# A change to a kernel

A Trainium2 kernel in raw Bass. Each change is traced through the code before it is run; then its result is given, and at the end why.

## The inputs

From the reference program:

~~~python
D_MODEL = 1024
BATCH = 1
SEQ = 2048
DEPTH = 1
DEC_BATCH = 1
DEC_SEQ = 512
PAST_LEN = 128
GRID_W = 64
ATT_HEADS = 8
ATT_HEAD_DIM = 64
D_ATT = ATT_HEADS * ATT_HEAD_DIM
WIN_ROWS = 8
WIN_COLS = 16
SSM_HEADS = 8
SSM_HEAD_DIM = 64
D_SSM = SSM_HEADS * SSM_HEAD_DIM
SSM_GROUPS = 2
D_STATE = 128
D_CONV = 5
CHUNK = 128
D_MIX = D_ATT + D_SSM
CONV_CH = D_SSM + 2 * SSM_GROUPS * D_STATE
D_IN_PROJ = 3 * D_ATT + D_SSM + CONV_CH + 2 * SSM_HEADS
D_FF = ((8 * D_MODEL + 3 * 256 - 1) // (3 * 256)) * 256
EPS = 1e-6
kernel_name = 'hymba_natten_ssd_encoder'
_drawn_inputs = setup_inputs
def setup_inputs(seed: int = 0) -> dict:
    key = jax.random.key(seed)
    ks = jax.random.split(key, 24)
    f32 = jnp.float32
    L = DEPTH
    def nrm(k, shape, scale):
        return jax.random.normal(k, shape, f32) * scale
    def gain(k, shape):
        return 1.0 + 0.05 * jax.random.normal(k, shape, f32)
    def dt_bias(k):
        u = jax.random.uniform(k, (L, SSM_HEADS), f32)
        dt = jnp.exp(u * (math.log(0.1) - math.log(0.001)) + math.log(0.001))
        return dt + jnp.log(-jnp.expm1(-dt))
    return {
        'x_prompt': jax.random.normal(ks[0], (BATCH, SEQ, D_MODEL), f32),
        'x_sample': jax.random.normal(ks[1], (DEC_BATCH, DEC_SEQ, D_MODEL), f32),
        'norm1_w': gain(ks[2], (L, D_MODEL)),
        'w_in': nrm(ks[3], (L, D_MODEL, D_IN_PROJ), D_MODEL ** -0.5),
        'q_norm_w': gain(ks[4], (L, ATT_HEAD_DIM)),
        'k_norm_w': gain(ks[5], (L, ATT_HEAD_DIM)),
        'rpb': nrm(ks[6], (L, ATT_HEADS, 2 * WIN_ROWS - 1, 2 * WIN_COLS - 1), 0.1),
        'conv_w': nrm(ks[7], (L, D_CONV, CONV_CH), D_CONV ** -0.5),
        'conv_b': nrm(ks[8], (L, CONV_CH), 0.01),
        'dt_bias_f': dt_bias(ks[9]),
        'dt_bias_b': dt_bias(ks[10]),
        'A_log_f': jnp.log(jax.random.uniform(ks[11], (L, SSM_HEADS), f32, 1.0, 16.0)),
        'A_log_b': jnp.log(jax.random.uniform(ks[12], (L, SSM_HEADS), f32, 1.0, 16.0)),
        'D_skip': gain(ks[13], (L, SSM_HEADS)),
        'ssm_norm_w': gain(ks[14], (L, D_SSM)),
        'w_out': nrm(ks[15], (L, D_MIX, D_MODEL), D_MIX ** -0.5),
        'norm2_w': gain(ks[16], (L, D_MODEL)),
        'w_gate': nrm(ks[17], (L, D_MODEL, D_FF), D_MODEL ** -0.5),
        'w_up': nrm(ks[18], (L, D_MODEL, D_FF), D_MODEL ** -0.5),
        'w_down': nrm(ks[19], (L, D_FF, D_MODEL), D_FF ** -0.5),
    }
def setup_inputs(seed=0):
    import zlib
    import numpy as np
    out = dict(_drawn_inputs(seed))
    spreads = {}
    factors = {'q_norm_w': 8.0, 'k_norm_w': 8.0, 'rpb': 6.425, 'conv_b': 6.035, 'D_skip': 6.128}
    for name, (base, spread) in spreads.items():
        noise = np.random.default_rng([zlib.crc32(name.encode()), seed]).standard_normal(out[name].shape)
        drawn = base * np.exp(spread * noise) if base else spread * noise
        out[name] = __import__('jax').numpy.asarray(drawn.astype(out[name].dtype))
    for name, factor in factors.items():
        out[name] = (out[name] * factor).astype(out[name].dtype)
    return out
~~~

## The kernel

This version passes the check below. Parts that the changes do not touch are left out, as marked.

~~~python
from contextlib import ExitStack, contextmanager
import concourse.bass as bass
from concourse import mybir
ALU = mybir.AluOpType
ACT = mybir.ActivationFunctionType
AX_X = mybir.AxisListType.X
F32 = mybir.dt.float32
F32R = mybir.dt.float32r
BF16 = mybir.dt.bfloat16
P = 128
D_MODEL = 1024
D_FF = 2816
TB = 512
SEQ, DEC_SEQ = 2048, 512
T = SEQ + DEC_SEQ
NTB = T // TB
KD = D_MODEL // P
KF = D_FF // P
TT = TB // P
HEADS = 8
HEAD = 64
# ... lines 22 to 31 left out
PR, PC = 4 + 2 * WIN_ROWS - 1 + 4, 16 + 2 * WIN_COLS - 1 + 16
# ... lines 33 to 36 left out
FP = KF // 2
PAIR_TILES = [(q, q + 4) for q in range(4)] + [(q + 4, q + 8) for q in range(4, 8)] + [(q + 8, q + 10) for q in (8, 9)]
# ... lines 39 to 43 left out
    def sem(name):
        held.append(nc.alloc_semaphore(prefix + name))
        return held[-1]
# ... lines 47 to 49 left out
def split_products(pe, out, w_hi, w_lo, x_hi, x_lo, first, last, resumed=False):
# ... lines 51 to 53 left out
def in_proj_phase(nc, x, w_in, cols, qk_w, bias_pad, copies, ident_dram, w_ffn, w_down, q_s, k_s, v_s, z_s, dtT, xbcT, xcT,
# ... lines 55 to 60 left out
    LAST = D_IN_PROJ - P
    KH = KD // 2
    KX = CONV_CH // P
    HALO = D_CONV // 2
    CB = 4
    LAST_CONVS = (3, 3, 2, 2, 3, 1, 2, 0)
    OPS = 7
    with ExitStack() as ctx:
        def sb(name, shape, dt=F32):
            return ctx.enter_context(nc.sbuf_tensor("i_" + name, shape, dt))
        sem = ctx.enter_context(phase_semaphores(nc, "i_"))
        def some(name, n):
            return [sem(f"{name}{i}") for i in range(n)]
        ident = sb("ident", [P, P])
        par_cols = sb("cols", [P, KD, 8])
# ... lines 76 to 166 left out
        def convs(tb, s, conv):
            if isinstance(tb, int) and tb == NTB - 1:
                both = [(tb - 1, j) for j in range(KX)] + [(tb, j) for j in range(KX)]
                behind = [sum(LAST_CONVS[:max(0, n - 4)]) for n in (s, s + 1)]
# ... lines 171 to 176 left out
        def _(sp):
# ... lines 178 to 183 left out
            def load_slot(tb, s):
# ... lines 185 to 187 left out
                if s < 4:
                    dst = raw[:, par].rearrange("p (k c) -> p k c", k=KD)
                    src = w_src[:, :, XBC0 + 2 * P * s:XBC0 + 2 * P * (s + 1)]
                else:
                    c0, k0 = COL[s - s % 2], KH * (s % 2)
                    dst = raw[:, par].rearrange("p (k c) -> p k c", k=KH)
                    src = w_src[:, k0:k0 + KH, c0:c0 + TB]
# ... lines 195 to 224 left out
            def store(tb, s, conv):
                if s < 4:
                    for ft in (2 * s, 2 * s + 1):
                        u, w = ft % 4, tb * USES + ft // 4
                        sp.wait_ge(ev_ready[u], w + 1)
                        sp.dma_start(xbcT[ft * P:(ft + 1) * P, bass.ds(xbc_col(tb), TB)], ev[:, u]) \
                          .then_inc(ev_stored[u], 16)
                if s == 3:
                    sp.wait_ge(dt_loaded, 32)
                    sp.wait_ge(dt_ev_ready, tb + 1)
                    sp.dma_start(dtT[:, bass.ds(tb * TB, TB)], dt_ev[P - 2 * HEADS:P]).then_inc(dt_stored, 16)
                if s % 2 and s > 4:
                    store_rows(tb, s, {5: z_s, 7: v_s, 9: q_s, 11: k_s}[s])
# ... lines 238 to 261 left out
        def _(act):
# ... lines 263 to 270 left out
            def x_squares(tb, u):
                act.wait_ge(x_loaded[u], 16 * (tb + 1))
                act.wait_ge(x_sq_done, TT * tb + u)
                act.activation(junk[:], x_t[:, u], ACT.Square, accum_out=x_ss[:, u:u + 1]).then_inc(x_sq_done, 1)
            def make_rstd(tb):
                act.preload_act_table_set(LOG_EXP)
                act.wait_ge(x_sq_done, TT * (tb + 1))
                act.activation(x_ln[:], x_ss[:], ACT.Ln, scale=1.0 / D_MODEL, bias=eps[:]).then_inc(x_ln_done, 1)
                act.wait_ge(x_ln_done, tb)
                act.wait_ge(xn_done, TT * tb)
                act.activation(x_rstd[:], x_ln[:], ACT.Exp, scale=-0.5).then_inc(x_rstd_done, 1)
            def first_rstd(u):
# ... lines 283 to 285 left out
                act.activation(junk[:], x_t[:, u], ACT.Square, accum_out=x_ss[:, col]).then_inc(x_sq_done, 1)
# ... lines 287 to 290 left out
                act.activation(x_rstd[:, col], x_ln[:, col], ACT.Exp, scale=-0.5).then_inc(first_rstd_done, 1)
            def h_high(tb, u):
                tok = slice(u * P, (u + 1) * P)
                act.wait_ge(h_f_done, TT * tb + u + 1)
                act.copy(h_hi[:, :, tok], h_f[:, :, tok]).then_inc(h_hi_done, 1)
# ... lines 296 to 312 left out
            def head_rstd(tb, s, u):
                m = tb * 2 + (s - 9) // 2
                act.wait_ge(ss_done[u], m + 1)
                act.activation(ss_ln[:, u], ss[:, u], ACT.Ln, scale=1.0 / HEAD, bias=eps[:]).then_inc(ln_done[u], 1)
                act.wait_ge(ln_done[u], m + 1)
                act.activation(rstd[:, u], ss_ln[:, u], ACT.Exp, scale=-0.5).then_inc(rstd_done[u], 1)
            def token_block(tb, more, conv):
                for s in range(SLOTS):
                    if s + 1 < SLOTS or more:
                        split_slot(tb, s + 1)
                    if s < 4:
                        for ft in (2 * s, 2 * s + 1):
# ... lines 325 to 327 left out
                            act.copy(ev[:, u], acc[:, u]).then_inc(ev_ready[u], 1)
                    if s == 3:
                        act.wait_ge(dt_ready, tb + 1)
                        act.wait_ge(dt_stored, 16 * tb)
                        act.copy(dt_ev[96:P], ps_dt[96:P]).then_inc(dt_ev_ready, 1)
# ... lines 333 to 373 left out
            act.copy(dt_hi[:], dt_raw[:]).then_inc(dt_hi_done, 1)
            blocks(act, token_block)
        @block.vector
        def _(dve):
# ... lines 378 to 382 left out
            def scale_x(tb, u):
# ... lines 384 to 387 left out
                dve.tensor_scalar(x_t[:, u], x_t[:, u], x_rstd[:, u:u + 1], None, ALU.mult).then_inc(xn_done, 1)
            def gain_h(tb, u):
                dve.wait_ge(h_turned, TT * tb + u + 1)
                dve.wait_ge(h_lo_done, TT * tb)
                dve.tensor_tensor(h_f[:, :, u * P:(u + 1) * P], turn_bank(tb, u),
                                  par_cols[:, :, 0:1].broadcast_to([P, KD, P]), ALU.mult).then_inc(h_f_done, 1)
# ... lines 394 to 475 left out
        def _(pool):
# ... lines 477 to 499 left out
            def make_ops(n):
                buf = n % 2
                pool.wait_ge(ops_loaded[buf], 32 * (n // 2 + 1))
                first, second, third, fourth = (ops[:, buf, q] for q in range(4, 8))
                if n < 2 * FP:
                    a21, a11, a12, a22 = (ops[:, buf, q] for q in range(4))
                    pool.tensor_tensor(first, a21, a22, ALU.add).then_inc(ops_made, 1)
                    pool.tensor_tensor(third, a11, a21, ALU.subtract).then_inc(ops_made, 1)
                    pool.wait_ge(ops_made, 4 * n + 1)
                    pool.tensor_tensor(second, first, a11, ALU.subtract).then_inc(ops_made, 1)
                    pool.wait_ge(ops_made, 4 * n + 3)
                    pool.tensor_tensor(fourth, a12, second, ALU.subtract).then_inc(ops_made, 1)
                else:
                    b11, b12, b21, b22 = (ops[:, buf, q] for q in range(4))
                    pool.tensor_tensor(first, b12, b11, ALU.subtract).then_inc(ops_made, 1)
                    pool.tensor_tensor(third, b22, b12, ALU.subtract).then_inc(ops_made, 1)
                    pool.wait_ge(ops_made, 4 * n + 1)
                    pool.tensor_tensor(second, b22, first, ALU.subtract).then_inc(ops_made, 1)
# ... lines 518 to 520 left out
                dst = w_ops[n // 2, n % 2] if n < 2 * FP else wd_ops[n - 2 * FP]
                pool.dma_start(dst, ops[:, buf, 4:8]).then_inc(ops_stored[buf], 16)
# ... lines 523 to 552 left out
        def _(pe):
# ... lines 554 to 562 left out
            def token_block(tb, more, conv):
                pe.wait_ge(h_lo_done, TT * (tb + 1))
                for s in range(SLOTS):
                    par = s % 2
                    pe.wait_ge(slot_lo_done[par], tb * (SLOTS // 2) + s // 2 + 1)
                    if s < 4:
                        hi = w_hi[:, par].rearrange("p (k c) -> p k c", k=KD)
                        lo = w_lo[:, par].rearrange("p (k c) -> p k c", k=KD)
                        for half in range(2):
# ... lines 572 to 574 left out
                            for k in range(KD):
                                last = split_products(pe, acc[:, u], hi[:, k, c], lo[:, k, c], h_hi[:, k], h_lo[:, k],
# ... lines 577 to 585 left out
                    if s >= 4:
                        kh = s % 2
                        hi = w_hi[:, par].rearrange("p (k c) -> p k c", k=KH)
                        lo = w_lo[:, par].rearrange("p (k c) -> p k c", k=KH)
                        for u in range(TT):
                            tok = slice(u * P, (u + 1) * P)
                            if kh == 0:
                                pe.wait_ge(ev_ready[u], tb * USES + USE[s])
                            for k in range(KH):
                                last = split_products(pe, acc[:, u], h_hi[:, kh * KH + k, tok], h_lo[:, kh * KH + k, tok],
                                                      hi[:, k], lo[:, k], kh + k == 0, kh * KH + k == KD - 1)
# ... lines 597 to 608 left out
def attention_phase(nc, q_s, k_s, v_s, copies, masks, ident_dram, mixT):
    NT = 20
    COLT = 4
    BANDS = NT // COLT
    NTOK = T // P
    FIRST = [0, 1, 3, 5, 8]
    COUNT = [3, 4, 4, 3, 2]
    BIAS_ROW = [4, 0, 0, 0, 4]
    COL = [0, 8, 24, 32]
# ... lines 618 to 624 stand in the diff
    BR, BC = 16, 48
    with ExitStack() as ctx:
        def sb(name, shape, dt=F32):
            return ctx.enter_context(nc.sbuf_tensor("a_" + name, shape, dt))
        sem = ctx.enter_context(phase_semaphores(nc, "a_"))
        def some(name, n):
            return [sem(f"{name}{i}") for i in range(n)]
        ident = sb("ident", [P, P])
        qa = [sb(f"qa{i}", [P, T], F32R) for i in range(2)]
        qb = [sb(f"qb{i}", [P, T], F32R) for i in range(2)]
        ka = [sb(f"ka{i}", [P, T], F32R) for i in range(2)]
        kb = [sb(f"kb{i}", [P, T], F32R) for i in range(2)]
        v = sb("v", [P, 2, COLT * KG, HEAD])
        q_raw = sb("q_raw", [P, 2, NTOK, 2, HEAD])
        k_raw = sb("k_raw", [P, 2, NTOK, 2, HEAD])
        bias = sb("bias", [P, 2, BR, BC])
        prob = sb("prob", [P, 4, TB])
# ... lines 642 to 655 stand in the diff
        first_loaded = some("first_loaded", BANDS)
        v_loaded = some("v_loaded", 2)
        bias_loaded = some("bias_loaded", 2)
        qa_high = sem("qa_high")
        q_turned = sem("q_turned")
        k_turned = sem("k_turned")
        qa_out = sem("qa_out")
        qb_out = sem("qb_out")
        ka_out = sem("ka_out")
        kb_out = sem("kb_out")
        scored = sem("scored")
        score_seen = sem("score_seen")
        topped = sem("topped")
# ... lines 669 to 679 stand in the diff
                eng.wait_ge(s, n)
        def pairs(eng, body):
            body(0, True, False)
            with eng.Fori(1, HEADS // 2 - 1) as i:
                body(i, False, False)
            body(HEADS // 2 - 1, False, True)
        def number(head):
# ... lines 687 to 692 stand in the diff
            if a >= lag:
                return head, a - lag
            if first and head[1] == 0:
                return None
            return ((head[0], 0) if head[1] == 1 else (head[0] - 1, 1)), a - lag + NT
        block = ctx.enter_context(nc.Block())
        @block.sync
        def _(sp):
# ... lines 701 to 704 left out
            def load_qk(head):
                d = bass.ds(number(head) * HEAD, HEAD)
# ... lines 707 to 709 left out
            def load_bias(head):
                for i in range(8):
                    at = bass.ds(number(head) * (PR * PC) + (7 - i) * PC, BR * PC)
                    src = skewed[:, at].rearrange("j (r c) -> j r c", c=PC)[:, :, 0:BC]
                    sp.dma_start(bias[16 * i:16 * i + 16, head[1]], src).then_inc(bias_loaded[head[1]], 16)
            def load_v(head):
                d = bass.ds(number(head) * HEAD, HEAD)
                for c in range(COLT):
                    for r in range(4):
                        sp.dma_start(v[32 * r:32 * r + 32, head[1], c * KG:(c + 1) * KG],
                                     v_src[r, COL[c]:COL[c] + 32, :, d]).then_inc(v_loaded[head[1]], 16)
            for g in range(BANDS):
                t = slice(g * TT, (g + 1) * TT)
                for twin in range(2):
                    sp.dma_start(q_raw[:, 0, t, twin], q_src[:, t, 0:HEAD]).then_inc(first_loaded[g], 16)
                    sp.dma_start(k_raw[:, 0, t, twin], k_src[:, t, 0:HEAD]).then_inc(first_loaded[g], 16)
                if g == 0:
                    sp.dma_start(ident[:], ident_dram).then_inc(const_loaded, 16)
# ... lines 728 to 732 left out
            with sp.Fori(0, HEADS // 2 - 1) as i:
                for par in range(2):
                    head = (i, par)
                    sp.wait_ge(q_turned, BANDS * (number(head) + 1))
                    sp.wait_ge(k_turned, BANDS * (number(head) + 1))
                    load_qk((i + 1, par))
                    sp.wait_ge(topped, NT * (number(head) + 1))
                    load_bias((i + 1, par))
                    sp.wait_ge(weighed, NT * (number(head) + 1))
# ... lines 742 to 765 stand in the diff
        def _(dve):
            def out_q_low(head, g):
                n, cols, low = BANDS * number(head) + g, slice(g * TB, (g + 1) * TB), slice(HEAD, 2 * HEAD)
                dve.wait_ge(q_turned, n + 1)
                dve.wait_ge(qa_high, n + 1)
                side = qa[head[1]][low, cols].rearrange("p (t i j) -> p t i j", t=COLT, i=8)
                dve.tensor_tensor(side, by_tile(ps_q[low]), side.bitcast(F32), ALU.subtract).then_inc(qa_out, 1)
            def out_k_low(head, g):
                n, cols = BANDS * number(head) + g, slice(g * TB, (g + 1) * TB)
                wait(dve, scored, NT * (number(head) - 1))
                dve.wait_ge(ka_out, n + 1)
                dve.tensor_tensor(kb[head[1]][0:HEAD, cols], ps_k[0:HEAD].rearrange("p t c -> p (t c)"),
                                  ka[head[1]][0:HEAD, cols].bitcast(F32), ALU.subtract).then_inc(kb_out, 1)
            def add_bias(head, a):
                G, b, c = NT * number(head) + a, a // COLT, a % COLT
                rows = COUNT[b] * 4
                n = COUNT[b] * P
                if a == 0:
                    dve.wait_ge(bias_loaded[head[1]], 16 * 8 * (head[0] + 1))
                dve.wait_ge(scored, G + 1)
                wait(dve, p_turned, G - 3)
                dve.sem_inc(score_seen, 1)
                dve.tensor_tensor_reduce(
                    prob[:, a % 4, 0:n].rearrange("p (r c) -> p r c", c=32),
                    ps_s[a % 2][:, 0:n].rearrange("p (r c) -> p r c", c=32),
                    bias[:, head[1], BIAS_ROW[b]:BIAS_ROW[b] + rows, BIAS_COL[c]:BIAS_COL[c] + 32],
                    1.0, LOWEST, ALU.add, ALU.max, top[:, a % 4:a % 4 + 1]).then_inc(topped, 1)
            def negate(head, a):
                G = NT * number(head) + a
# ... lines 795 to 817 stand in the diff
                    ahead = not (last and par == 1)
# ... lines 819 to 844 stand in the diff
                n, cols = BANDS * number(head) + g, slice(g * TB, (g + 1) * TB)
                wait(act, scored, NT * (number(head) - 1))
# ... lines 847 to 874 stand in the diff
                for par in range(2):
                    head = (i, par)
                    ahead = not (last and par == 1)
                    at = FIRST_GROUP_AT if first and par == 0 else GROUP_AT
                    for a in range(NT):
                        late = behind(head, a, LAG_TURN, first)
                        if late:
                            out_p(*late)
                        exp(head, a)
                        if ahead and a - 3 in at:
# ... lines 885 to 898 stand in the diff
                out_p(end, a)
            store(end, BANDS - 2)
            store(end, BANDS - 1)
        @block.tensor
        def _(pe):
            def turn_q(head, g):
                n = BANDS * number(head) + g
                if isinstance(head[0], int) and head == (0, 0):
                    pe.wait_ge(first_loaded[g], 64)
                elif g == 0:
                    pe.wait_ge(qk_loaded[head[1]], 64 * (head[0] + head[1]))
                wait(pe, qa_out, n)
                for t in range(TT):
                    last = pe.transpose(ps_q[:, t], q_raw[:, head[1], g * TT + t].rearrange("p s d -> p (s d)"), ident[:])
                last.then_inc(q_turned, 1)
            def turn_k(head, g):
                n = BANDS * number(head) + g
                wait(pe, ka_out, n)
                wait(pe, kb_out, n)
                for t in range(TT):
                    last = pe.transpose(ps_k[:, t], k_raw[:, head[1], g * TT + t].rearrange("p s d -> p (s d)"), ident[:])
                last.then_inc(k_turned, 1)
            def scores(head, a):
                G, b, c, par = NT * number(head) + a, a // COLT, a % COLT, head[1]
                if a == 0:
                    pe.wait_ge(masks_set[par], 32)
                    for s in (qa_out, qb_out, ka_out, kb_out):
                        pe.wait_ge(s, BANDS * (number(head) + 1))
                wait(pe, topped, G - 1)
                rows = slice(4 * FIRST[b], 4 * (FIRST[b] + COUNT[b]))
                cols = slice(COL[c], COL[c] + 32)
                def queries(x, k):
                    return x[par][0:k, a * P:(a + 1) * P]
                def keys(x, k):
                    return x[par][0:k].rearrange("p (r c) -> p r c", c=GRID_W)[:, rows, cols]
                out = ps_s[a % 2][:, 0:COUNT[b] * P].rearrange("p (r c) -> p r c", c=32)
                pe.matmul(out, queries(qa, P), keys(ka, P), start=True, stop=False)
                pe.matmul(out, queries(qb, MASK0 + MASKS), keys(kb, MASK0 + MASKS), start=False, stop=True) \
# ... lines 937 to 943 stand in the diff
                last.then_inc(p_turned, 1)
            def weigh(head, a):
                G, b, c, par = NT * number(head) + a, a // COLT, a % COLT, head[1]
# ... lines 947 to 958 stand in the diff
                    ahead = not (last and par == 1)
# ... lines 960 to 971 stand in the diff
                            turn_k(following(head), at[a - 3])
            pe.wait_ge(const_loaded, 16)
            for g in range(BANDS):
                turn_q((0, 0), g)
                turn_k((0, 0), g)
# ... lines 977 to 985 stand in the diff
    LAST, FIRST = SEQ // P - 1, SEQ // P
    H2 = 2 * HEADS
    SMALLEST = 1.2e-38
    GH = HEADS // GROUPS
    GW = GH * HEAD
    A_, NB, E_, DT, CD, W_ = (H2 * i for i in range(6))
    KX, KB = D_SSM // P, GROUPS
    with ExitStack() as ctx:
        def sb(name, shape, dt=F32):
            return ctx.enter_context(nc.sbuf_tensor("s_" + name, shape, dt))
        sem = ctx.enter_context(phase_semaphores(nc, "s_"))
        def two(name):
            return [sem(name + "0"), sem(name + "1")]
        ident = sb("ident", [P, P])
# ... lines 1000 to 1012 left out
        def heads(x):
            return x.rearrange("p (h d) -> p h d", d=HEAD)
        def by_head(x, n=HEAD):
            return x.unsqueeze(2).broadcast_to([P, x.shape[1], n])
# ... lines 1017 to 1019 left out
        with ExitStack() as ctx1:
            def sb1(name, shape, dt=F32):
                return ctx1.enter_context(nc.sbuf_tensor("s1_" + name, shape, dt))
            def ps1(name, shape):
                return ctx1.enter_context(nc.psum_tensor("s1_" + name, shape, F32))
# ... lines 1025 to 1078 left out
            def at(c):
# ... lines 1080 to 1084 left out
            with nc.Block() as block:
                @block.sync
                def _(sp):
                    sp.dma_start(ident[:], ident_dram).then_inc(const_loaded, 16)
# ... lines 1089 to 1094 left out
                    src = xcT.rearrange("(k p) t -> p k t", p=P)
# ... lines 1096 to 1110 left out
                def _(dve):
# ... lines 1112 to 1146 left out
                    pf, px, total = sums(ps_x[0]), sums(ps_x[1]), sums(ps_b[0])
# ... lines 1148 to 1169 left out
                    def weigh_x(i, par, c):
                        dve.wait_ge(cut_done[par], i)
                        dve.tensor_copy(tab_c[:, par:par + 1], tab[:, at(c), CD:CD + 2 * H2]).then_inc(tab_out[par], 1)
# ... lines 1173 to 1187 left out
                def _(act):
# ... lines 1189 to 1200 left out
                    def out_x(i, par, c):
                        act.wait_ge(x_turned[par], i + 1)
                        act.copy(flat(x_tok[:, at(c)]), ps_x[par][:].rearrange("p k c -> p (k c)")).then_inc(x_out[par], 1)
                        act.wait_ge(s_ready[par], i)
                        act.copy(b_tok[:, par], ps_b[par][:, 0:KB].rearrange("p k c -> p (k c)")).then_inc(b_out[par], 1)
                        act.copy(sums_bf[0:H2, bass.ds(c * P, P)], ps_b[par][0:H2, KB]).then_inc(sum_high_done[par], 1)
                    def out_s(i, par, c):
                        act.wait_ge(sum_rest_done[par], i + 1)
                        act.copy(sum_mid[:, bass.ds(c * P, P)], sum_rest[:, par]).then_inc(sum_mid_done[par], 1)
                        act.wait_ge(s_ready[par], i + 1)
                        act.copy(flat(s_f[:, at(c)]), ps_s[par][0][:]).then_inc(s_out[par], 1)
                    ahead(act, out_x, out_s)
                @block.gpsimd
                def _(pool):
# ... lines 1215 to 1222 left out
                    def next_a(i, par, c):
                        if not isinstance(i, int) or i > 0:
                            pool.wait_ge(x_turned[par], i)
                        pool.tensor_copy(a_now[:, par].unsqueeze(2), a_f_b[:, :, at(c)]).then_inc(a_ready[par], 1)
                    next_a(0, 0, NCH - 1)
                    pool.wait_ge(tables_made, 1)
                    def pair(i, last):
                        c = NCH - 1 - 2 * i if last else pool.snap(NCH - 1 - 2 * i)
                        for par in range(2):
# ... lines 1232 to 1238 left out
                            pool.tensor_tensor(heads(h_cut[:, par]), heads(flat(h_b[:, at(c - par + 1)])),
                                               by_head(tab_c[:, par, HEADS:H2]), ALU.mult).then_inc(cut_done[par], 1)
# ... lines 1241 to 1284 left out
        with ExitStack() as ctx2:
            def sb2(name, shape, dt=F32):
                return ctx2.enter_context(nc.sbuf_tensor("s2_" + name, shape, dt))
            def ps2(name, shape):
                return ctx2.enter_context(nc.psum_tensor("s2_" + name, shape, F32))
# ... lines 1290 to 1309 left out
            ps_t = ps2("ps_t", [P, KX, P])
# ... lines 1311 to 1319 left out
            t_out = sem("t_out")
# ... lines 1321 to 1354 left out
            with nc.Block() as block:
                @block.sync
                def _(sp):
                    src = xcT.rearrange("(k p) t -> p k t", p=P)
                    dst = mixT.rearrange("(k p) t -> p k t", p=P)
# ... lines 1360 to 1368 left out
                    def store(i, par):
                        sp.wait_ge(t_out, chunk(i, par) + 1)
                        sp.dma_start(dst[:, K0:, bass.ds(chunk(i, par) * P, P)], gT[:, par]).then_inc(g_stored[par], 16)
# ... lines 1372 to 1467 left out
                def _(act):
                    def decays(i, par, quarters):
                        c = chunk(i, par)
                        act.wait_ge(y_ready[par], i)
                        for q in quarters:
# ... lines 1473 to 1482 left out
                            for h in range(GH):
                                at = NB + d * HEADS + g * GH + h
# ... lines 1485 to 1487 left out
                    def group_rstd(i, par):
                        act.wait_ge(gated[par], i + 1)
                        for g in range(GROUPS):
                            act.activation(junk[:, par, g], g_t[:, par, g * GW:(g + 1) * GW], ACT.Square,
                                           accum_out=ss[:, par, g:g + 1]).then_inc(sq_done[par], 1)
# ... lines 1493 to 1580 left out
def out_proj_phase(nc, mixT, w_out, x, norm_w, ident_dram, x1, h_ops):
    PAIRS = T // P // 2
    BANKS = D_MODEL // TB
    KH = KD // 2
    with ExitStack() as ctx:
        def sb(name, shape, dt=F32):
            return ctx.enter_context(nc.sbuf_tensor("o_" + name, shape, dt))
        sem = ctx.enter_context(phase_semaphores(nc, "o_"))
        def two(name):
            return [sem(name + "0"), sem(name + "1")]
        ident = sb("ident", [P, P])
# ... lines 1592 to 1690 left out
        def _(dve):
# ... lines 1692 to 1702 left out
            def scale(i, par):
                dve.wait_ge(rstd_done[par], i + 1)
                dve.wait_ge(turned[par], i)
                dve.tensor_scalar(xn[:, par], x1_t[:, par], rstd[:, par:par + 1], None, ALU.mult) \
                   .then_inc(xn_done[par], 1)
# ... lines 1708 to 1797 left out
def ffn_up_phase(nc, h_ops, w_ffn, w_ops, hid_ops):
    KH = KD // 2
    SLOTS = 7
    RING = 2 * SLOTS
# ... lines 1802 to 1804 left out
    NB = 448
    BANK = (0, 1, 2, 3, 0, 2, 3)
    QUARTER = {0: 1, 4: 2, 5: 3}
    SUM = {1: 1, 2: 2, 3: 0, 6: 3}
    C11, C12, C21, C22 = range(4)
    with ExitStack() as ctx:
        def sb(name, shape, dt=F32):
            return ctx.enter_context(nc.sbuf_tensor("u_" + name, shape, dt))
        sem = ctx.enter_context(phase_semaphores(nc, "u_"))
        def some(name, n):
            return [sem(f"{name}{i}") for i in range(n)]
# ... lines 1816 to 1847 left out
        def wait(eng, s, n):
            if not isinstance(n, int) or n > 0:
                eng.wait_ge(s, n)
        def pairs(eng, body):
            for b in range(3):
                if b == 0:
                    body(b, 0, False, False)
                lo = 1 if b == 0 else 0
# ... lines 1856 to 1867 left out
        def _(sp):
            def load_w(g, n):
                i, j, mat = g % FP, n // 2, n % 2
                if j in QUARTER:
                    src = w_ffn[i, mat, :, QUARTER[j]].rearrange("p k c -> p (k c)")
                else:
                    src = w_ops[i, mat, :, SUM[j]]
# ... lines 1875 to 1879 left out
            def put(g, j, tile):
                b, i = g // FP, g % FP
                n = BLOCK_N[b]
                return sp.dma_start(hid_ops[j, i, :, BLOCK_AT[b]:BLOCK_AT[b] + n], tile[:, 0:n])
# ... lines 1884 to 1900 left out
            for g in range(3 * FP):
                end = g == 3 * FP - 1
# ... lines 1903 to 2066 left out
        def _(pe):
# ... lines 2068 to 2087 left out
            def pair(b, g, new_h, end):
                first = isinstance(g, int) and g == 0
# ... lines 2090 to 2092 left out
def ffn_down_phase(nc, hid_ops, w_down, wd_ops, x1, y):
    SLOTS = 7
    RING = 10
    BLOCKS = ((0, 4), (4, 3), (7, 3))
    WHOLE = {0: (0, 0), 2: (1, 0), 6: (1, 1)}
    SUM = {1: 1, 3: 2, 4: 0, 5: 3}
    BANKS = (0, 1, 0, 1, 0, 1, 0)
    OUT = {2: (0, 0), 4: (1, 1), 5: (1, 0), 6: (0, 1)}
# ... lines 2101 to 2103 left out
    with ExitStack() as ctx:
        def sb(name, shape, dt=F32):
            return ctx.enter_context(nc.sbuf_tensor("d_" + name, shape, dt))
        sem = ctx.enter_context(phase_semaphores(nc, "d_"))
        def some(name, n):
            return [sem(f"{name}{i}") for i in range(n)]
        raw = sb("raw", [P, RING, 2 * TB])
        hi = sb("hi", [P, RING, 2 * TB], F32R)
        lo = sb("lo", [P, RING, 2 * TB], F32R)
# ... lines 2113 to 2141 left out
        def following(n):
            return [(b, j) for b in range(len(BLOCKS)) for j in range(SLOTS)
                    if n == min((b * SLOTS + j + 1) * FP + AFTER - 1, len(STEPS) - 1)]
# ... lines 2145 to 2166 left out
            def store(b, j):
                e = turn(b, j)
                sp.wait_ge(y_made, e + 1)
                for t, r in enumerate(rows(b, j)):
                    sp.dma_start(y[r, out_cols(j)], y_t[:, e % 2, t]).then_inc(y_stored[e % 2], 16)
# ... lines 2172 to 2322 left out
    cols = np.zeros((P, KD, 8), np.float32)
# ... lines 2324 to 2335 left out
        cols=cols, qk_rows=np.broadcast_to(qk, (P,) + qk.shape), head_rows=np.broadcast_to(heads, (P,) + heads.shape),
        ssm_gain=by_partition(np, weights["ssm_norm_w"], D_SSM // P), norm2=by_partition(np, weights["norm2_w"], KD),
        ident=np.eye(P, dtype=np.float32), ident_bf=np.eye(P).astype(mybir.dt.np(BF16)),
# ... lines 2339 to 2349 left out
~~~

## The check

Each version is built for the chip and then run in the instruction-level simulator with its race detector on. The run must end, and the outputs must be finite and agree with the reference within bounds. A version can fail by a data race, a semaphore race, a deadlock, NaN or inf, wrong values, a read of memory that it has not written, or a refusal by the build. The simulator fills memory that was never written with NaN and refuses most reads of bytes that still belong to an earlier tile.

## Change 1, to the kernel above

~~~diff
--- before.py
+++ after.py
@@ -618,7 +618,7 @@
     BIAS_COL = [16, 8, 8, 0]
     ROWS = T // GRID_W
     KG = ROWS // 4
-    LAG_TURN, LAG_PV = 2, 3
+    LAG_TURN, LAG_PV, LAG_OUT, LAG_MIX, LAG_PUT, LAG_STORE = 2, 3, 4, 6, 7, 8
     GROUP_AT = {0: 0, 4: 1, 7: 2, 10: 3, 13: 4}
     FIRST_GROUP_AT = {3 * g + 1: g for g in range(BANDS)}
     MASK0, MASKS = HEAD, 48
@@ -642,14 +642,16 @@
         probT = sb("probT", [P, 2, TT, P])
         top = sb("top", [P, 4])
         neg_top = sb("neg_top", [P, 4])
-        total = sb("total", [P, 4])
-        inv = sb("inv", [P, 4])
+        total = sb("total", [P, 2, COLT])
+        inv = sb("inv", [P, 2, COLT])
+        o_tok = sb("o_tok", [P, NT, 2, HEAD])
         outT = sb("outT", [P, T])
         ps_s = [ctx.enter_context(nc.psum_tensor(f"a_ps_s{i}", [P, TB], F32)) for i in range(2)]
         ps_p = [ctx.enter_context(nc.psum_tensor(f"a_ps_p{i}", [P, TT, P], F32)) for i in range(2)]
         ps_q = ctx.enter_context(nc.psum_tensor("a_ps_q", [P, TT, P], F32))
         ps_k = ctx.enter_context(nc.psum_tensor("a_ps_k", [P, TT, P], F32))
-        ps_o = ctx.enter_context(nc.psum_tensor("a_ps_o", [P, COLT, P], F32))
+        ps_o = ctx.enter_context(nc.psum_tensor("a_ps_o", [P, 2, COLT, HEAD], F32))
+        ps_t = ctx.enter_context(nc.psum_tensor("a_ps_t", [P, COLT, P], F32))
         const_loaded = sem("const_loaded")
         masks_set = some("masks_set", 2)
         qk_loaded = some("qk_loaded", 2)
@@ -669,11 +671,12 @@
         biased = sem("biased")
         exped = sem("exped")
         inverted = sem("inverted")
-        scaled = some("scaled", 2)
         p_turned = sem("p_turned")
         p_out = sem("p_out")
         weighed = sem("weighed")
         o_out = sem("o_out")
+        o_turned = sem("o_turned")
+        t_out = sem("t_out")
         o_stored = some("o_stored", BANDS)
         def wait(eng, s, n):
             if not isinstance(n, int) or n > 0:
@@ -687,6 +690,11 @@
             return 2 * head[0] + head[1]
         def following(head):
             return (head[0], 1) if head[1] == 0 else (head[0] + 1, 0)
+        def band_slot(head, b):
+            return (head[1] + b) % 2
+        def band_behind(head, a, lag, first):
+            late = behind(head, a, lag, first)
+            return (late[0], late[1] // COLT) if late and late[1] % COLT == COLT - 1 else None
         def by_tile(bank):
             return bank.rearrange("p t c -> p (t c)").rearrange("p (i t j) -> p t i j", i=8, t=COLT)
         def behind(head, a, lag, first):
@@ -742,24 +750,24 @@
                     load_v((i + 1, par))
         @block.gpsimd
         def _(pool):
-            def scale(head, a):
-                G, n = NT * number(head) + a, COUNT[a // COLT] * P
-                pool.wait_ge(inverted, G + 1)
-                pool.tensor_tensor(prob[:, a % 4, 0:n], prob[:, a % 4, 0:n],
-                                   inv[:, a % 4:a % 4 + 1].broadcast_to([P, n]), ALU.mult).then_inc(scaled[1], 1)
+            def twin_q_high(head, g):
+                n, cols = BANDS * number(head) + g, slice(g * TB, (g + 1) * TB)
+                wait(pool, scored, NT * (number(head) - 1))
+                pool.wait_ge(qa_high, n + 1)
+                high = qa[head[1]][0:HEAD, cols].bitcast(F32)
+                pool.tensor_scalar(qb[head[1]][0:HEAD, cols], high, 1.0, None, ALU.mult).then_inc(qb_out, 1)
             def pair(i, first, last):
                 for par in range(2):
-                    head = (i, par)
-                    for a in range(NT):
-                        late = behind(head, a, 1, first)
-                        if late and late[1] % 2 == 1:
-                            scale(*late)
+                    if not (last and par == 1):
+                        for g in range(BANDS):
+                            twin_q_high(following((i, par)), g)
             for i in range(2):
                 for side, which in ((qb[i], 0), (kb[i], 1)):
                     pool.dma_start(side[MASK0:MASK0 + MASKS], masks[:, which].bitcast(F32R)) \
                         .then_inc(masks_set[i], 16)
+            for g in range(BANDS):
+                twin_q_high((0, 0), g)
             pairs(pool, pair)
-            scale((HEADS // 2 - 1, 1), NT - 1)
             for b in range(BANDS):
                 pool.wait_ge(o_stored[b], 16 * HEADS // 2)
         @block.vector
@@ -795,23 +803,22 @@
                 dve.wait_ge(topped, G + 1)
                 dve.tensor_scalar(neg_top[:, a % 4:a % 4 + 1], top[:, a % 4:a % 4 + 1], -1.0, None, ALU.mult) \
                    .then_inc(biased, 1)
-            def invert(head, a):
-                G = NT * number(head) + a
-                dve.wait_ge(exped, G + 1)
-                dve.reciprocal(inv[:, a % 4:a % 4 + 1], total[:, a % 4:a % 4 + 1]).then_inc(inverted, 1)
-            def scale(head, a):
-                G, n = NT * number(head) + a, COUNT[a // COLT] * P
-                dve.wait_ge(inverted, G + 1)
-                dve.tensor_scalar(prob[:, a % 4, 0:n], prob[:, a % 4, 0:n], inv[:, a % 4:a % 4 + 1], None, ALU.mult) \
-                   .then_inc(scaled[0], 1)
+            def invert(head, b):
+                B, s = BANDS * number(head) + b, band_slot(head, b)
+                dve.wait_ge(exped, COLT * (B + 1))
+                dve.reciprocal(inv[:, s], total[:, s]).then_inc(inverted, 1)
             def out_band(head, b):
-                lo = HEAD * head[1]
-                dve.wait_ge(weighed, NT * number(head) + COLT * (b + 1))
-                if head[1] == 0:
-                    wait(dve, o_stored[b], 16 * head[0])
-                dst = outT[lo:lo + HEAD, b * TB:(b + 1) * TB].rearrange("p (i t j) -> p t i j", i=8, t=COLT)
-                src = ps_o[lo:lo + HEAD].rearrange("p t (i j) -> p t i j", i=8)
-                dve.tensor_copy(dst, src).then_inc(o_out, 1)
+                B, s = BANDS * number(head) + b, band_slot(head, b)
+                dve.wait_ge(weighed, COLT * (B + 1))
+                dve.wait_ge(inverted, B + 1)
+                wait(dve, o_turned, BANDS * head[0] + b + 1 - BANDS)
+                dve.tensor_tensor(o_tok[:, COLT * b:COLT * (b + 1), head[1]], ps_o[:, s],
+                                  inv[:, s].unsqueeze(2).broadcast_to([P, COLT, HEAD]), ALU.mult).then_inc(o_out, 1)
+            def put(i, b):
+                dve.wait_ge(o_turned, BANDS * i + b + 1)
+                wait(dve, o_stored[b], 16 * i)
+                dst = outT[:, b * TB:(b + 1) * TB].rearrange("p (i t j) -> p t i j", i=8, t=COLT)
+                dve.tensor_copy(dst, ps_t[:].rearrange("p t (i j) -> p t i j", i=8)).then_inc(t_out, 1)
             def pair(i, first, last):
                 for par in range(2):
                     head = (i, par)
@@ -819,26 +826,27 @@
                     at = FIRST_GROUP_AT if first and par == 0 else GROUP_AT
                     for a in range(NT):
                         add_bias(head, a)
-                        late = behind(head, a, 1, first)
-                        if late:
-                            invert(*late)
                         negate(head, a)
-                        if late and late[1] % 2 == 0:
-                            scale(*late)
                         if ahead and a - 4 in at:
                             out_q_low(following(head), at[a - 4])
                         if ahead and a - 5 in at:
                             out_k_low(following(head), at[a - 5])
-                        late = behind(head, a, LAG_PV, first)
-                        if late and late[1] % COLT == COLT - 1:
-                            out_band(late[0], late[1] // COLT)
+                        late = band_behind(head, a, LAG_OUT, first)
+                        if late:
+                            invert(*late)
+                            out_band(*late)
+                        late = band_behind(head, a, LAG_PUT, first)
+                        if late and late[0][1] == 1:
+                            put(late[0][0], late[1])
             for g in range(BANDS):
                 out_q_low((0, 0), g)
                 out_k_low((0, 0), g)
             pairs(dve, pair)
             end = (HEADS // 2 - 1, 1)
-            invert(end, NT - 1)
+            put(end[0], BANDS - 2)
+            invert(end, BANDS - 1)
             out_band(end, BANDS - 1)
+            put(end[0], BANDS - 1)
         @block.scalar
         def _(act):
             def out_q_high(head, g):
@@ -847,28 +855,25 @@
                 act.wait_ge(q_turned, n + 1)
                 act.copy(qa[head[1]][:, cols].rearrange("p (t i j) -> p t i j", t=COLT, i=8), by_tile(ps_q[:])) \
                    .then_inc(qa_high, 1)
-            def twin_q_high(head, g):
-                n, cols = BANDS * number(head) + g, slice(g * TB, (g + 1) * TB)
-                act.wait_ge(qa_high, n + 1)
-                act.copy(qb[head[1]][0:HEAD, cols], qa[head[1]][0:HEAD, cols].bitcast(F32)).then_inc(qb_out, 1)
             def out_k(head, g):
                 n, cols = BANDS * number(head) + g, slice(g * TB, (g + 1) * TB)
                 wait(act, scored, NT * (number(head) - 1))
                 act.wait_ge(k_turned, n + 1)
                 act.copy(ka[head[1]][:, cols], ps_k[:].rearrange("p t c -> p (t c)")).then_inc(ka_out, 1)
             def exp(head, a):
-                G, n = NT * number(head) + a, COUNT[a // COLT] * P
+                G, n, s, c = NT * number(head) + a, COUNT[a // COLT] * P, band_slot(head, a // COLT), a % COLT
                 act.wait_ge(biased, G + 1)
-                wait(act, inverted, G - 3)
+                if c == 0:
+                    wait(act, inverted, BANDS * number(head) + a // COLT - 1)
                 act.activation(prob[:, a % 4, 0:n], prob[:, a % 4, 0:n], ACT.Exp, bias=neg_top[:, a % 4:a % 4 + 1],
-                               accum_out=total[:, a % 4:a % 4 + 1]).then_inc(exped, 1)
+                               accum_out=total[:, s, c:c + 1]).then_inc(exped, 1)
             def out_p(head, a):
                 G, n = NT * number(head) + a, COUNT[a // COLT]
                 act.wait_ge(p_turned, G + 1)
                 wait(act, weighed, G - 1)
                 act.copy(probT[:, a % 2, 0:n], ps_p[a % 2][:, 0:n]).then_inc(p_out, 1)
             def store(head, b):
-                act.wait_ge(o_out, BANDS * number(head) + b + 1)
+                act.wait_ge(t_out, BANDS * head[0] + b + 1)
                 act.dma_start(mixT[bass.ds(head[0] * P, P), b * TB:(b + 1) * TB], outT[:, b * TB:(b + 1) * TB]) \
                    .then_inc(o_stored[b], 16)
             def pair(i, first, last):
@@ -885,14 +890,12 @@
                             out_q_high(following(head), at[a - 3])
                         if ahead and a - 4 in at:
                             out_k(following(head), at[a - 4])
-                            twin_q_high(following(head), at[a - 4])
-                        late = behind(head, a, LAG_PV + 2, first)
-                        if late and late[0][1] == 1 and late[1] % COLT == COLT - 1:
-                            store(late[0], late[1] // COLT)
+                        late = band_behind(head, a, LAG_STORE, first)
+                        if late and late[0][1] == 1:
+                            store(*late)
             for g in range(BANDS):
                 out_q_high((0, 0), g)
                 out_k((0, 0), g)
-                twin_q_high((0, 0), g)
             pairs(act, pair)
             end = (HEADS // 2 - 1, 1)
             for a in range(NT - LAG_TURN, NT):
@@ -937,7 +940,7 @@
                   .then_inc(scored, 1)
             def turn_p(head, a):
                 G = NT * number(head) + a
-                pe.wait_ge(scaled[a % 2], (NT // 2) * number(head) + a // 2 + 1)
+                pe.wait_ge(exped, G + 1)
                 wait(pe, p_out, G - 1)
                 for j in range(COUNT[a // COLT]):
                     last = pe.transpose(ps_p[a % 2][:, j], prob[:, a % 4, j * P:(j + 1) * P], ident[:])
@@ -947,12 +950,18 @@
                 if a == 0:
                     pe.wait_ge(v_loaded[par], 16 * 16 * (head[0] + 1))
                 if c == 0:
-                    wait(pe, o_out, BANDS * number(head) + b)
+                    wait(pe, o_out, BANDS * number(head) + b - 1)
                 pe.wait_ge(p_out, G + 1)
                 for j in range(COUNT[b]):
-                    last = pe.matmul(ps_o[HEAD * par:HEAD * (par + 1), c], v[:, par, c * KG + FIRST[b] + j],
-                                     probT[:, a % 2, j], start=j == 0, stop=j == COUNT[b] - 1)
+                    last = pe.matmul(ps_o[:, band_slot(head, b), c], probT[:, a % 2, j],
+                                     v[:, par, c * KG + FIRST[b] + j], start=j == 0, stop=j == COUNT[b] - 1)
                 last.then_inc(weighed, 1)
+            def turn_o(i, b):
+                pe.wait_ge(o_out, BANDS * (2 * i + 1) + b + 1)
+                wait(pe, t_out, BANDS * i + b)
+                for t in range(COLT):
+                    last = pe.transpose(ps_t[:, t], o_tok[:, COLT * b + t].rearrange("p s d -> p (s d)"), ident[:])
+                last.then_inc(o_turned, 1)
             def pair(i, first, last):
                 for par in range(2):
                     head = (i, par)
@@ -960,12 +969,15 @@
                     at = FIRST_GROUP_AT if first and par == 0 else GROUP_AT
                     for a in range(NT):
                         scores(head, a)
+                        late = behind(head, a, LAG_TURN, first)
+                        if late:
+                            turn_p(*late)
                         late = behind(head, a, LAG_PV, first)
                         if late:
                             weigh(*late)
-                        late = behind(head, a, LAG_TURN, first)
-                        if late:
-                            turn_p(*late)
+                        late = band_behind(head, a, LAG_MIX, first)
+                        if late and late[0][1] == 1:
+                            turn_o(late[0][0], late[1])
                         if ahead and a - 2 in at:
                             turn_q(following(head), at[a - 2])
                         if ahead and a - 3 in at:
@@ -977,9 +989,11 @@
             pairs(pe, pair)
             end = (HEADS // 2 - 1, 1)
             weigh(end, NT - LAG_PV)
+            turn_o(end[0], BANDS - 2)
             for a in range(NT - LAG_TURN, NT):
                 turn_p(end, a)
                 weigh(end, a)
+            turn_o(end[0], BANDS - 1)
 def ssd_phase(nc, xcT, dtT, z_s, head_rows, norm_cols, tri, tri_masks, pick, ident_dram, ident_bf_dram, mixT):
     NCH = T // P
     PAIRS = NCH // 2
~~~

### Trace

1. Hunks in order.
- Constants: LAG_OUT, LAG_MIX, LAG_PUT, LAG_STORE = 4, 6, 7, 8.
- Buffers: `total`, `inv` become [P, 2, COLT]; new `o_tok` [P, 20, 2, 64]; `ps_o` becomes [P, 2, COLT, HEAD]; new `ps_t` [P, COLT, P].
- Semaphores: `scaled` removed; `o_turned`, `t_out` added.
- Helpers `band_slot`, `band_behind`.
- Pool: `scale` removed; `twin_q_high` arrives from ACT as a `tensor_scalar` into `qb`.
- DVE: `invert` per band; `out_band` multiplies `ps_o[:, s]` by `inv` into `o_tok`; `put` copies `ps_t` to `outT`.
- DVE loop and tail rescheduled.
- ACT: `exp` accumulates into `total[:, s, c]`; `store` waits `t_out`, lag 8.
- PE: `turn_p` waits `exped`; `weigh` swaps operands, writes `ps_o[:, slot, c]`, waits one count less on `o_out`; new `turn_o`; loop order and tail.

2. PSUM space. `ps_s` 2 banks, `ps_p` 2 banks, `ps_q`, `ps_k` one each. `ps_o` is 2 × 4 × 64 × 4 = 2048 bytes, `ps_t` 4 × 128 × 4 = 2048 bytes. The sum is 8 × 2048 = 16384 bytes, exactly the 16 KiB of a partition. Every tensor is a whole bank, so both slots of `ps_o` (bytes 0–1023 and 1024–2047) lie in one bank, on all 128 partitions.

3. SBUF space per partition, in bytes: `ident` 512; eight q/k tensors 8 × 10240 = 81920; `v` 2 × 40 × 64 × 4 = 20480; `q_raw`, `k_raw` 20480 each; `bias` 2 × 16 × 48 × 4 = 6144; `prob` 8192; `probT` 4096; `outT` 10240; `o_tok` 10240; small columns under 200. About 182900, against roughly 208 KiB (212992). It fits with 30 KB to spare.

4. Slot numbering. With B = 5·number(head) + b and number = 2i + par, B mod 2 = (par + b) mod 2 = `band_slot`. Consecutive bands alternate slots across heads too: head (0,0) band 4 is B = 4, slot 0; head (0,1) band 0 is B = 5, slot 1.

5. `ps_o`, reuse of the same bytes. `weigh` at c == 0 runs `wait(pe, o_out, BANDS * number(head) + b - 1)`, that is `o_out` ≥ B − 1. `out_band` increments once per band in order, so bands 0..B−2 have been read. Band B−2 is the last user of the slot. For B = 2: `o_out` ≥ 1, band 0 read out of slot 0. Byte-wise this closes.

6. `ps_o`, the bank. Is the DVE read of band B−1 ordered against the PE writes of band B? `out_band` for band 0 waits `weighed` ≥ 4 and `inverted` ≥ 1, then reads `ps_o[:, 0]`. `weigh((0,0), 4)` is band 1, c = 0, G = 4: its `o_out` count is 0, so `wait` emits nothing; it waits only `p_out` ≥ 5 and writes `ps_o[:, 1, 0]`. Positions: PE issues `weigh(3)` at a = 6 and `weigh(4)` at a = 7 (LAG_PV = 3). DVE issues `out_band(0)` at a = 7 (LAG_OUT = 4), after `add_bias(7)` and `negate(7)`.
Chains into `weigh(4)`: `scores(7)` waits `topped` ≥ 6; `turn_p(5)` waits `exped` ≥ 6, from `negate(5)`; `p_out` ≥ 5 follows `turn_p(4)`. All come from DVE work at a ≤ 5, before `out_band(0)`. So `weigh(4)` does not follow the read.
The other direction: DVE at a = 7 has waited `scored` ≥ 8, `p_turned` ≥ 4, `weighed` ≥ 4, none of which covers `weigh(4)`, issued after `scores(7)` and `turn_p(5)`.
`weigh(5)` at a = 8 follows `scores(8)` (`topped` ≥ 7) and `turn_p(6)` (`negate(6)`); still unordered. The Trainium skill, "PSUM — Partial Sum Buffer", states that a TensorE write and a VectorE read on one bank and quadrant collide even at disjoint columns, and that guarding has to go by bank, not address. The old wait, `o_out` ≥ B, kept PE off the bank until band B−1 was out; the new one does not. The same gap recurs at B = 7 (wait 6, band 6 unread) and B = 39 (wait 38). This is an unordered same-bank pair from the first band boundary on.

7. Accumulation flags in `ps_o`. Each group over j opens with `start=j == 0` and finishes before the next opens; the clear touches bits only, and finished columns keep their data. Values are unharmed. Operands: lhsT `probT[:, a % 2, j]` [128, 128], rhs `v` slice [128, 64], output [128, 64] fp32; shapes agree.

8. `total` and `inv`. `exp` at c == 0 waits `inverted` ≥ B − 1, so `invert(B−2)` has read the slot. `invert(B)` waits `exped` ≥ 4(B + 1). Does `invert(B)` overwrite `inv[:, s]` before `out_band(B−2)` has read it? The writer is two bands later on the same engine, with `out_band(B−1)` and eight `add_bias` calls between. An explicit chain: `weigh(4B)` waits `o_out` ≥ B − 1 at PE position 4B + 3, but `invert(B)` at DVE a = 4B + 7 follows `add_bias(4B+7)` waiting on `scores(4B+7)`, issued after that wait. Closed through `scored`.

9. `o_tok`, `ps_t`, `outT`. `turn_o(i, b)` waits `o_out` ≥ 5(2i+1) + b + 1, both heads written: for (0,0), 6. `out_band` of pair i waits `o_turned` ≥ 5(i−1) + b + 1, the earlier transpose of that band. `turn_o` waits `t_out` ≥ 5i + b, the previous `put`; `put` waits `o_turned` ≥ 5i + b + 1 and `o_stored[b]` ≥ 16i. `ps_t` is thus strictly alternated. `store` waits `t_out` ≥ 5i + b + 1.

10. Deadlock. For last tile g of a band: `weigh` at PE g+3, `out_band` at DVE g+4, `turn_o` at PE g+6, `put` at DVE g+7, `store` at ACT g+8. `exp(4B)` needs `invert(B−2)` at DVE 4B − 1; `weigh(4B)` needs the same position. All waits point backward. Tail: in the last head the loop covers `out_band` for bands up to 3 (a = 19), `turn_o` up to band 2 (a = 17), `put` up to 2 (a = 18), `store` up to 2 (a = 19). Tails add bands 3 and 4: `turn_o(3,3)` needs `o_out` ≥ 39, met at a = 19; `turn_o(3,4)` needs 40, after `weigh(19)`, and `t_out` ≥ 19, after `put(3,3)`. No cycle.

11. Removed `scale` waits. `turn_p` now waits `exped` ≥ G + 1 directly; `add_bias` still waits `p_turned` ≥ G − 3 for `prob`, which also implies `exp(G−4)` has read `neg_top`. Covered.

12. Pool `twin_q_high`. It waits `qa_high` ≥ n + 1 and `scored` ≥ 20(number − 1), touches SBUF partitions 0–63 only, apart from the mask rows 64–111 and the DVE write to `qa` rows 64–127. `qb_out` counts 40 in order from one engine. The Trainium skill does not say whether GpSimd may write a float32r output; a refusal there is possible, not shown.

13. Weighing. Counts, slots and tails hold. The fault printed in the code is step 6: PE matmuls into `ps_o[:, 1]` and the DVE read of `ps_o[:, 0]` share one bank with no semaphore between them, on every band boundary, first at bands 0 and 1 of head (0,0). A build refusal of the Pool write would come earlier but rests on nothing shown. The forecast is a PSUM bank conflict reported as a data race.

Verdict before the run: it fails with a data race (chance of passing: 14 in 100).

### Result

The version failed with a data race.

~~~text
PsumBankConflict: PSUM bank conflict (core 0): DVE READ(a_ps_o) and the earlier PE WRITE(a_ps_o) both use PSUM bank 6, partitions 0-31, and nothing orders them: the earlier instruction is PE instruction #3264 and engine DVE is only synchronized with PE instructions through #3256.
Prior Instruction I-7510 :  PE Matmult out=[dt.float32@a_ps_o_set+256:[[512, 128], [1, 64]]] in=[dt.float32@a_v_set+256:[[5120, 128], [1, 64]], dt.float32@a_probT_set+384:[[1024, 128], [1, 128]]] start_tensor_calc=False stop_tensor_calc=True tile_size=(128, 128) tile_position=(0, 0)  update:S[a_weighed]++1
Current Instruction I-5103 : DVE TensorTensor wait:S[a_inverted]>=1 out=[dt.float32@a_o_tok_set:[[2560, 128], [128, 4], [1, 64]]] in=[dt.float32@a_ps_o_set:[[512, 128], [1, 256]], dt.float32@a_inv_set:[[8, 128], [1, 4], [0, 64]]] op=AluOpType.mult  update:S[a_o_out]++1
~~~

## Trying a fix

Step 6 found this. PE instruction #3264, the `weigh` matmul at `a_ps_o_set+256`, writes slot 1 while the DVE multiply reads slot 0 of bank 6, and DVE has followed PE only through #3256. The repair is an `o_out` wait counted by bank: B, not B − 1.

~~~diff
--- before.py
+++ after.py
@@ -951,5 +951,5 @@
                     pe.wait_ge(v_loaded[par], 16 * 16 * (head[0] + 1))
                 if c == 0:
-                    wait(pe, o_out, BANDS * number(head) + b - 1)
+                    wait(pe, o_out, BANDS * number(head) + b)
                 pe.wait_ge(p_out, G + 1)
                 for j in range(COUNT[b]):
~~~

With `o_out` ≥ B the first matmul of band B follows the read of band B − 1, and the next read already waits for `weighed`. The risk is a deadlock: `weigh(4B)` stands at PE position 4B + 3, `out_band(B-1)` at the same DVE position. That read needs `scores(4B+3)`, issued first, and `weighed` ≥ 4B, so no cycle closes. What remains is a hidden second fault, such as the Pool write into float32r. Chance of passing: 88 in 100.

The patched version passed the check.

The run confirms that `o_out` ≥ B removes the bank conflict and that the later counts and tails hold in the simulator; the patched version was not run on a chip. The patch cures the fault. It gives up the overlap of band B's matmuls with the DVE read of band B − 1, so the second slot of `ps_o` buys none. Giving each slot its own bank would keep that overlap, but the eight banks are full.

## Why change 1 failed

The rule, from the message and the Trainium skill, "PSUM — Partial Sum Buffer": two engines on one bank and quadrant must be ordered, even at disjoint columns. Before the change, the wait without `- 1` kept PE off the bank until the previous band was read. That page says a chip raises a collision error and the reader can get wrong data when the accesses overlap (not run).

The trace in hindsight. Steps 2 and 6 decided it and hold: the byte count puts both slots in one bank, and the missing order is on the pair that the message prints.

Step 8 gives a chain that does not reach the last band: for B = 39 there is no `add_bias(4B+7)`, because `invert(end, BANDS - 1)` stands in the tail. Its conclusion holds there by another wait: `put(end[0], BANDS - 2)` stands just before it and waits `o_turned` ≥ 19, and the `turn_o` that gives this count waits `o_out` ≥ 39.

Step 12 left open whether the build allows Pool to write the float32r `qb`. The failing version was built and reached the simulator, so the build accepts it, and the eight full banks of step 2 as well. The failing run stopped at the first band boundary. The patched version ran to the end with the later counts and tails of steps 8 to 10, and no second fault showed.

To carry over. When a change double-buffers a PSUM tensor by a slot index and lowers the writer's wait by one count, add up the bytes per partition: if both slots lie in one 2 KiB bank and share a 32-partition quadrant, one engine's access to one slot still needs an order against another engine's access to the other, as here the PE write against the DVE read.
